# A change to a kernel

A Trainium2 kernel in raw Bass. Each change is traced through the code before it is run; then its result is given, and at the end why.

## The inputs

From the reference program:

~~~python
D_MODEL = 1024
BATCH = 1
SEQ = 512
DEPTH = 1
DEC_BATCH = 8
DEC_SEQ = 16
PAST_LEN = 1024
CHUNK = 64
CONV_W = 4
LRU_WIDTH = 1024
LRU_HEADS = 8
LRU_BLOCK = LRU_WIDTH // LRU_HEADS
LRU_C = 8.0
D_INNER = 2 * D_MODEL
SSD_HEAD_DIM = 64
SSD_HEADS = D_INNER // SSD_HEAD_DIM
SSD_GROUPS = 4
HEADS_PER_GROUP = SSD_HEADS // SSD_GROUPS
D_STATE = 128
SSD_CONV_DIM = D_INNER + 2 * SSD_GROUPS * D_STATE
N_BRANCH = 2
FFN_DIM = 2816
EPS = 1e-6
IN_COLS = 2 * LRU_WIDTH + D_INNER + SSD_CONV_DIM + SSD_HEADS + N_BRANCH * D_MODEL
kernel_name = 'hybrid_rglru_ssd_macaron_stream_step'
~~~

The reference program's inputs, by name, type and shape:

~~~text
x_prompt: float32 [1, 512, 1024]
x_sample: float32 [8, 16, 1024]
state_lru_conv: float32 [1, 8, 3, 1024]
state_lru_h: float32 [1, 8, 1024]
state_ssd_conv: float32 [1, 8, 3, 3072]
state_ssd_h: float32 [1, 8, 32, 64, 128]
norm_ffn1_g: float32 [1, 1024]
ffn1_w_up: float32 [1, 1024, 5632]
ffn1_w_down: float32 [1, 2816, 1024]
norm_mix_g: float32 [1, 1024]
w_in: float32 [1, 1024, 9248]
b_gate: float32 [1, 2048]
lru_conv_w: float32 [1, 4, 1024]
lru_conv_b: float32 [1, 1024]
lru_w_rg: float32 [1, 8, 128, 128]
lru_b_rg: float32 [1, 1024]
lru_w_ig: float32 [1, 8, 128, 128]
lru_b_ig: float32 [1, 1024]
lru_lambda: float32 [1, 1024]
ssd_conv_w: float32 [1, 4, 3072]
ssd_conv_b: float32 [1, 3072]
ssd_dt_bias: float32 [1, 32]
ssd_A_log: float32 [1, 32]
ssd_D: float32 [1, 32]
ssd_norm_g: float32 [1, 2048]
w_br_lru: float32 [1, 1024, 1024]
w_br_ssd: float32 [1, 2048, 1024]
w_out: float32 [1, 1024, 1024]
norm_ffn2_g: float32 [1, 1024]
ffn2_w_up: float32 [1, 1024, 5632]
ffn2_w_down: float32 [1, 2816, 1024]
norm_final_g: float32 [1024]
~~~

## The kernel

This version passes the check below. Parts that the changes do not touch are left out, as marked.

~~~python
from contextlib import ExitStack
import concourse.bass as bass
from concourse import mybir
F32 = mybir.dt.float32
F32R = mybir.dt.float32r
ACT = mybir.ActivationFunctionType
ALU = mybir.AluOpType
P = 128
D_MODEL = 1024
SEQ, DEC_B, DEC_L = 512, 8, 16
TOK = SEQ + DEC_B * DEC_L
HALF = TOK // 2
KT = D_MODEL // P
NT = TOK // P
FFN = 2816
FFN_GROUPS = [8, 8, 6]
HEADS, HD, NS = 32, 64, 128
GROUPS, HPG = 4, 8
PAIRS = HPG // 2
D_INNER = 2048
CONV_TILES = KT + 24
COL_GATE, COL_Z, COL_XBC, COL_DT, COL_MIX = 1024, 2048, 4096, 7168, 7200
HIST = 3
EXT_P = HIST + SEQ
EXT = EXT_P + DEC_B * (HIST + DEC_L)
TAIL = HIST * (1 + DEC_B)
# ... lines 27 to 31 left out
PRE_OUTS = 2 + 2 * NT
U_FFN1, O_FFN1 = 0, PRE_OUTS
U_LRU, O_LRU = U_FFN1 + FFN_UNITS, O_FFN1 + FFN_UNITS
U_DT, O_DT = U_LRU + 2 * KT, O_LRU + 2 * KT
# ... lines 36 to 43 stand in the diff
O_TAIL, TAIL_OUTS = O_MRG + KT, 5
U_OUT, O_OUT = U_MRG + KT, O_TAIL + TAIL_OUTS
U_FFN2, O_FFN2 = U_OUT + KT, O_OUT + KT
U_END, O_FIN = U_FFN2 + FFN_UNITS, O_FFN2 + FFN_UNITS
# ... lines 48 to 54 stand in the diff
LA = 8
SA_BT, SA_L, SA_ES = 1, 2, 3
SA = 3
SV_CBM, SV_XD, SV_XDD, SV_G, SV_T1, SV_T2, SV_H0, SV_H1, SV_Y = range(1, 10)
SV, SV_Y_LAST = 9, 7
SV_GRP = 4 * SV + SV_Y_LAST
SP_XT, SP_CB, SP_SEG, SP_YD, SP_E, SP_YO, SP_ST = range(1, 8)
SP, SP_GRP = 7, 4 * 7 + 6
# ... lines 63 to 72 stand in the diff
def halves(ap):
    return ap.rearrange("p (h c) -> p h c", h=2)
def sampled(ap):
    return ap.rearrange("p (b c) -> p b c", b=DEC_B)
def layer(nc, x_prompt, x_sample, state_lru_conv, state_lru_h, state_ssd_conv, state_ssd_h,
# ... lines 78 to 83 left out
    ctx = ExitStack()
    with ctx:
        def sb(stack, name, shape, dt=F32):
            return stack.enter_context(nc.sbuf_tensor(name, shape, dt))
        s = {n: ctx.enter_context(nc.semaphore(n)) for n in SEMAPHORES}
        resid = sb(ctx, "resid", [P, KT, TOK])
        act_hi = sb(ctx, "act_hi", [P, KT, TOK], F32R)
        act_lo = sb(ctx, "act_lo", [P, KT, TOK], F32R)
# ... lines 92 to 94 left out
        ident = sb(ctx, "ident", [P, P])
        ones = sb(ctx, "ones", [P, P])
        le_mask = sb(ctx, "le_mask", [P, 2, P])
        gt_mask = sb(ctx, "gt_mask", [P, 2, P])
        gt_r = sb(ctx, "gt_r", [P, 2, P], F32R)
        seq_mask = sb(ctx, "seq_mask", [P, DEC_B])
# ... lines 101 to 107 stand in the diff
        head_vec = sb(ctx, "head_vec", [HEADS, 4])
        eps_col = sb(ctx, "eps_col", [P, 1])
        squares = sb(ctx, "squares", [P, 2, TOK])
        rstd = sb(ctx, "rstd", [P, TOK])
        rtmp = sb(ctx, "rtmp", [P, TOK])
        rvar = sb(ctx, "rvar", [P, TOK])
# ... lines 114 to 157 left out
        e_g = sb(mix, "e_g", [HPG, TOK])
        d_g = sb(mix, "d_g", [HPG, 1])
        eq = sb(mix, "eq", [P, PAIRS * (DEC_B + 1)])
# ... lines 161 to 166 stand in the diff
            cbm = sb(sc, "cbm", [P, P])
            b_tok = sb(sc, "b_tok", [P, P])
            xd = sb(sc, "xd", [P, HPG, HD])
            xdd = sb(sc, "xdd", [P, HPG, HD])
# ... lines 171 to 180 stand in the diff
        mix.close()
        pu = [ctx.enter_context(nc.psum_tensor(f"pu{i}", [P, 2, 512], F32)) for i in range(2)]
        pn = [ctx.enter_context(nc.psum_tensor(f"pn{i}", [P, 2, 512], F32)) for i in range(2)]
        x_spill = nc.dram_tensor("x_spill", [P, KT * TOK], F32, kind="Internal").ap()
# ... lines 185 to 194 left out
        h_src = state_ssd_h[0].rearrange("b (q two) p n -> q (two p) b n", two=2)
        h_dst = ssd_h_s[0].rearrange("b (q two) p n -> q (two p) b n", two=2)
        hp_dst = ssd_h_p[0, 0].rearrange("(q two) p n -> (two p) q n", two=2)
        def ffn_plan(u, o, ci):
            for gi, n in enumerate(FFN_GROUPS):
                yield gi, n, u, o, ci, u + 2 * n, o + 2 * n
                u, o, ci = u + 2 * n + KT, o + 2 * n + KT, ci + n
        block = ctx.enter_context(nc.Block())
        @block.sync
        def _(sp):
            def load(k, base, per, i, src, nk=KT, wide=False):
                side = (base + k) % 2
                if not (isinstance(i, int) and base + per * i + k < 2):
                    sp.wait_ge(s["w_lo_done"], per * i + (base + k - 1))
                dst = w_raw[:, side, 0:nk, :]
                if wide:
                    dst = w_raw[:, side, :, :].rearrange("p (k two) c -> p k (two c)", two=2)
# ... lines 212 to 229 left out
            for t in range(NT):
                src = x_prompt[0, t * P:(t + 1) * P, :] if t < NT - 1 else x_sample.rearrange("b l d -> (b l) d")
# ... lines 232 to 237 left out
            with sp.Fori(0, GROUPS) as g:
# ... lines 239 to 247 left out
                for r in range(4):
                    src = w_br_ssd[0][bass.ds(g * 512, 512), 256 * r:256 * (r + 1)].rearrange("(k p) c -> p k c", p=P)
# ... lines 250 to 262 left out
            for t in range(NT):
                sp.wait_ge(s["out_free"], O_FIN + t + 1)
                dst = y_prompt[0, t * P:(t + 1) * P, :] if t < NT - 1 else y_sample.rearrange("b l d -> (b l) d")
# ... lines 266 to 270 left out
        def _(pool):
# ... lines 272 to 300 left out
            pool.dma_start(x_spill, resid[:, :, :].rearrange("p k t -> p (k t)")).then_inc(s["spill"], 16)
            pool.memset(ext[:, 0:HIST], 0.0).then_inc(s["hist_in"], 1)
            pool.memset(acc_ssd[:, 0, :], 0.0).then_inc(s["htail_in"], 1)
            pool.memset(acc_ssd[:, 1:KT, :], 0.0).then_inc(s["acc_zero"], 1)
# ... lines 305 to 311 stand in the diff
                dst = tail[:, bass.ds(c, 1), :].rearrange("p o w -> p (o w)")
                pool.tensor_copy(dst[:, 0:HIST], ext[:, SEQ:EXT_P]).then_inc(s["tail_in"], 1)
                src = ext[:, EXT_P:EXT].rearrange("p (b c) -> p b c", b=DEC_B)[:, :, DEC_L:DEC_L + HIST]
                pool.tensor_copy(dst[:, HIST:TAIL].rearrange("p (b w) -> p b w", b=DEC_B), src).then_inc(s["tail_in"], 1)
# ... lines 316 to 322 left out
            def lru_tails(j):
                pool.wait_ge(s["lru_v"], j * LV + LV_SCAN)
                dst = h_tail[:, bass.ds(j, 1), :].rearrange("p o b -> p (o b)")
# ... lines 326 to 336 left out
            with pool.Fori(0, GROUPS) as g:
                pool.wait_ge(s["out_free"], g * GRP_OUTS + O_GRP)
                pool.dma_start(e_g[:, :], e_spill[bass.ds(g * HPG, HPG), :]).then_inc(s["eg_in"], 16)
                with nc.allow_non_contiguous_dma(reason="one number per head"):
                    pool.dma_start(d_g[:, :], ssd_D[0, bass.ds(g * HPG, HPG)].rearrange("(h o) -> h o", o=1)).then_inc(s["eg_in"], 16)
# ... lines 342 to 349 stand in the diff
                    c = g * PAIRS + (KT + q) if q < PAIRS else g + (KT + 16 + 4 * (q - PAIRS))
                    history(n, c)
                    last_rows(n, c)
                for t in range(NT):
                    if t > 0:
                        pool.wait_ge(s["ssd_p"], g * SP_GRP + (SP * (t - 1) + SP_SEG))
                    le = le_mask[:, t // (NT - 1), :].unsqueeze(1).to_broadcast([P, HPG, P])
                    for part, dst in ((da_hr, m_hi), (da_lo, m_lo)):
                        col = part[:, t, bass.ds(g * HPG, HPG)]
                        if part is da_hr:
# ... lines 360 to 371 stand in the diff
            pool.wait_ge(s["out_free"], O_TAIL)
            pool.dma_start(x_res[:, :, :].rearrange("p k t -> p (k t)"), x_spill).then_inc(s["reload"], 16)
            pool.wait_ge(s["out_free"], O_TAIL + TAIL_OUTS)
            pool.dma_start(lru_conv_p[0, 0], tail_rows[0:HIST, 0:D_MODEL]).then_inc(s["tails_out"], 16)
            pool.dma_start(ssd_conv_p[0, 0], tail_rows[0:HIST, D_MODEL:]).then_inc(s["tails_out"], 16)
            pool.dma_start(lru_conv_s[0].rearrange("b w c -> (b w) c"), tail_rows[HIST:TAIL, 0:D_MODEL]).then_inc(s["tails_out"], 16)
            pool.dma_start(ssd_conv_s[0].rearrange("b w c -> (b w) c"), tail_rows[HIST:TAIL, D_MODEL:]).then_inc(s["tails_out"], 16)
# ... lines 379 to 384 left out
        def _(pe):
# ... lines 386 to 399 left out
            def unit(ub, ob, per_u, per_o, i, hi, lo, nk=KT, ready=None):
                pe.wait_ge(s["w_lo_done"], i * per_u + (ub + 1))
                open_out(i * per_o + ob)
                products(out(ob), ub % 2, [(t, t) for t in range(nk)], hi, lo, ready)
            def norm_sum(sq_end):
                pe.wait_ge(s["sq_added"], sq_end)
                for h in range(2):
# ... lines 407 to 416 stand in the diff
                            unit(uu + k, ou + k, 2, 2, i, act_hi, act_lo,
                                 ready=cut if gi == 0 and k == 0 else None)
                    def hidden(k):
                        if k >= n - 2:
                            pe.wait_ge(s["ff_lo"], cc + (k + 1))
                    with pe.Fori(0, KT // 2) as i:
                        for k in range(2):
                            unit(ud + k, od + k, 2, 2, i, h_hi, h_lo, n, ready=hidden if k == 0 else None)
# ... lines 425 to 440 left out
            pe.transpose(pu[1][:, 0, 0:P], vec_rows[:, 0, :], ident[:, :]).then_inc(s["gates_mm"], 1)
            pe.transpose(pu[1][:, 0, P:P + V_SET1], vec_rows[0:V_SET1, 1, :], ident[0:V_SET1, 0:V_SET1])
            for c in range(KT):
# ... lines 444 to 455 stand in the diff
                    for h in range(2):
                        ins = pe.matmul(pn[w][:, h, 0:HALF], w_gates[:, w, :], xc[:, h * HALF:(h + 1) * HALF],
# ... lines 458 to 474 left out
            with pe.Fori(0, GROUPS) as g:
                def grp_unit(k, nk=KT):
                    unit(U_GRP + k, O_GRP + k, GRP_UNITS, GRP_OUTS, g, act_hi, act_lo)
                def sv(t, step):
                    pe.wait_ge(s["ssd_v"], g * SV_GRP + (SV * t + step))
                def scores(t):
                    tile = slice(t * P, (t + 1) * P)
                    if t == 0:
                        pe.wait_ge(s["xb_out"], g * 6 + 6)
                    else:
                        sv(t - 1, SV_T2)
                    for q in range(PAIRS):
                        ins = pe.transpose(pn[0][:, 0, q * P:(q + 1) * P], xf[:, q, tile], ident[:, :])
                    ins.then_inc(s["ssd_p"], 1)
                    pe.transpose(pn[0][:, 1, 0:P], xf[:, PAIRS, tile], ident[:, :])
                    pe.matmul(pn[0][:, 1, P:2 * P], xf[:, PAIRS, tile], xf[:, PAIRS + 1, tile],
                              start=True, stop=True).then_inc(s["ssd_p"], 1)
                    pe.wait_ge(s["m_built"], g * (2 * NT) + (2 * t + 2))
                    if t == 0:
                        pe.wait_ge(s["eq_cp"], g + 1)
                    elif t < NT - 1:
                        sv(t - 1, SV_H1)
                    else:
                        pe.wait_ge(s["hp_cp"], g + 1)
                    for b in range(2):
                        for part, m in enumerate((m_hi, m_lo)):
                            ins = pe.matmul(pn[1][:, b, :], gt_r[:, t // (NT - 1), :],
                                            m[:, 4 * b:4 * b + 4, :].rearrange("p h l -> p (h l)"),
                                            start=(part == 0), stop=(part == 1))
                    ins.then_inc(s["ssd_p"], 1)
                def inner(t):
                    sv(t, SV_G)
                    for h in range(HPG):
                        r = HD * (h % 2)
                        ins = pe.matmul(pn[0][r:r + HD, 0, (h // 2) * P:(h // 2 + 1) * P], xd[:, h, :], lmat[:, h, :],
                                        start=True, stop=True)
                    ins.then_inc(s["ssd_p"], 1)
                    for q in range(PAIRS):
                        ins = pe.matmul(pn[1][:, 0, q * P:(q + 1) * P], sel[:, q, :], e_g[:, t * P:(t + 1) * P],
                                        start=True, stop=True)
                    ins.then_inc(s["ssd_p"], 1)
                def gate_unit(f):
                    unit(U_GRP + UG_MIX + f, O_GRP + OG_MIX[f], GRP_UNITS, GRP_OUTS, g, act_hi, act_lo)
# ... lines 518 to 528 left out
                for t in range(NT - 1):
# ... lines 530 to 541 left out
                    ins.then_inc(s["ssd_p"], 1)
                    pe.matmul(pn[1][:, 1, :], b_tok[:, :], xdd[:, :, :].rearrange("p h d -> p (h d)"),
                              start=True, stop=True).then_inc(s["ssd_p"], 1)
                sv(NT - 2, SV_H1)
                for q in range(PAIRS):
# ... lines 547 to 563 stand in the diff
                        for b in range(DEC_B):
# ... lines 565 to 572 stand in the diff
                        q = 2 * qq + a
                        for b in range(2):
                            ins = pe.matmul(pu[o % 2][:, b, :], xdd[:, 2 * q:2 * q + 2, :].rearrange("p h d -> p (h d)"),
# ... lines 576 to 583 stand in the diff
                    for m in range(2):
# ... lines 585 to 591 stand in the diff
                    unit(U_MRG + m, O_MRG + m, 2, 2, i, yl_hi, yl_lo,
                         ready=(lambda t: pe.wait_ge(s["yl_lo_done"], t + 1)) if m == 0 else None)
# ... lines 594 to 601 left out
            for b in range(KT):
                ins = pe.transpose(pu[o % 2][0:1 + DEC_B, b // 4, (b % 4) * P:(b % 4 + 1) * P], h_tail[:, b, :], ident[:, :])
            ins.then_inc(s["out_ready"], 1)
            with pe.Fori(0, KT // 2) as i:
# ... lines 606 to 612 stand in the diff
                open_out(o)
                for k in range(KT):
                    ins = pe.transpose(pu[o % 2][:, k // 4, (k % 4) * P:(k % 4 + 1) * P], resid[:, k, t * P:(t + 1) * P], ident[:, :])
                ins.then_inc(s["out_ready"], 1)
        @block.scalar
        def _(act):
            def cut_weights(u, per, i):
                side = u % 2
                act.wait_ge(s[f"w_in{side}"], i * (8 * per) + 16 * (u // 2 + 1))
                act.activation(w_hi[:, side, :, :], w_raw[:, side, :, :], ACT.Copy).then_inc(s["w_hi_done"], 1)
            def take(u, o, per_u, per_o, i, ahead=True):
# ... lines 624 to 646 stand in the diff
                        act.activation(halves(ff_t[:, :]), out(ou), ACT.Tanh, scale=0.5).then_inc(s["ff_th"], 1)
                        take(uu + 1, ou + 1, 2, 2, i)
                        act.wait_ge(s["out_free"], i * 2 + (ou + 2))
                        act.activation(feature_tile(h_hi, i), ff_h[:, :], ACT.Copy).then_inc(s["ff_hi"], 1)
                    last = final and gi == len(FFN_GROUPS) - 1
                    with act.Fori(0, KT // 2 - (1 if last else 0)) as i:
                        for k in range(2):
                            take(ud + k, od + k, 2, 2, i)
                            if gi == len(FFN_GROUPS) - 1 and not final:
                                act.wait_ge(s["out_free"], i * 2 + (od + k + 1))
                                square_tile(i * 2 + (SQ_MIX + k), k, feature_tile(resid, i * 2 + k))
# ... lines 658 to 680 left out
            act.activation(lam_t[:, 1, :], lam_t[:, 0, :], ACT.Exp, scale=-1.0).then_inc(s["start_a"], 1)
            act.wait_ge(s["start_v"], 2)
            act.activation(lam_t[:, 3, :], lam_t[:, 2, :], ACT.Ln).then_inc(s["start_a"], 1)
# ... lines 684 to 692 stand in the diff
                act.activation(ext[:, HIST + HALF:EXT_P], pu[o % 2][:, 1, 0:SEQ - HALF], ACT.Copy).then_inc(s["ext_in"], 1)
                act.activation(ext[:, EXT_P:EXT].rearrange("p (b c) -> p b c", b=DEC_B)[:, :, HIST:],
                               sampled(pu[o % 2][:, 1, SEQ - HALF:HALF]), ACT.Copy).then_inc(s["ext_in"], 1)
# ... lines 696 to 741 left out
            with act.Fori(0, GROUPS) as g:
# ... lines 743 to 747 left out
                def gate(f):
                    m, kind = divmod(f, 2)
                    o = O_GRP + OG_MIX[f]
                    take(U_GRP + UG_MIX + f, o, GRP_UNITS, GRP_OUTS, g)
                    act.wait_ge(s["out_free"], g * GRP_OUTS + o)
                    if f > 0:
                        act.wait_ge(s["gate_out"], g * 64 + 16 * f)
                    act.activation(halves(gate_buf[f]), out(o), ACT.Tanh, scale=0.5,
                                   bias=v(g * 2 + (V_BG + kind * KT + m))).then_inc(s["gate_th"], 1)
                def gate_store(f):
                    m, kind = divmod(f, 2)
                    act.wait_ge(s["out_free"], g * GRP_OUTS + (O_GRP + OG_MIX[f] + 1))
                    act.dma_start(gate_spill[bass.ds(g * 2 + m, 1), :, kind * TOK:(kind + 1) * TOK].rearrange(
                        "o p t -> p (o t)"), gate_buf[f]).then_inc(s["gate_out"], 16)
# ... lines 762 to 768 left out
                for t in range(NT):
                    act.wait_ge(s["ssd_p"], g * SP_GRP + (SP * t + SP_CB))
                    act.activation(b_tok[:, :], pn[0][:, 1, 0:P], ACT.Copy).then_inc(s["ssd_a"], 1)
                    act.wait_ge(s["ssd_p"], g * SP_GRP + (SP * t + SP_SEG))
                    act.activation(lmat[:, :, :].rearrange("p (b h) l -> p b (h l)", b=2), pn[1][:, :, :],
                                   ACT.Exp).then_inc(s["ssd_a"], 1)
                    if t < NT - 2:
# ... lines 776 to 783 stand in the diff
                        act.dma_start(hp_dst[:, bass.ds(g * PAIRS, PAIRS), :], hp_rows[:, :, :]).then_inc(s["hp_out"], 16)
                for qq in range(2):
# ... lines 786 to 802 stand in the diff
                    take(U_GRP + UG_BR + r, O_GRP + OG_BR + 2 * r + 1, GRP_UNITS, GRP_OUTS, g)
                act.wait_ge(s["gate_out"], g * 64 + 64)
            act.wait_ge(s["out_free"], O_MRG)
            for k in range(KT):
                act.activation(yl_hi[:, k, :], resid[:, k, :], ACT.Copy).then_inc(s["yl_hi_done"], 1)
            with act.Fori(0, KT // 2) as i:
                for m in range(2):
                    take(U_MRG + m, O_MRG + m, 2, 2, i)
                    act.wait_ge(s["mg_v"], i * 2 + (m + 3))
                    act.activation(feature_tile(act_hi, i * 2 + m), feature_tile(resid, i * 2 + m),
                                   ACT.Copy).then_inc(s["mh_done"], 1)
            with act.Fori(0, KT // 2) as i:
                for k in range(2):
# ... lines 816 to 822 stand in the diff
                    act.wait_ge(s["fin_a"], 2 * t - 1)
                act.activation(y_sq, pu[(O_FIN + t) % 2][:, :, :], ACT.Square,
# ... lines 825 to 828 left out
        def _(dve):
            def stt(dst, a, scalar, b, op0, op1):
                return dve.scalar_tensor_tensor(out=dst, in0=a, scalar=scalar, in1=b, op0=op0, op1=op1)
            def cut_weights(u, per, i):
                side = u % 2
# ... lines 834 to 839 left out
                dve.wait_ge(s["out_ready"], i * per_o + (o + 1))
# ... lines 841 to 851 stand in the diff
                    dve.wait_ge(s["rs_step"], n * 4 + j)
                dve.wait_ge(s["rs_act"], n * 2 + 1)
                step(1, dve.tensor_scalar(halves(var), pn[0][:, :, 0:HALF], -0.5 * scale, -0.5 * EPS, ALU.mult, ALU.add))
                dve.wait_ge(s["rs_act"], n * 2 + 2)
                step(2, dve.tensor_tensor(t, var, r, ALU.mult))
# ... lines 857 to 874 stand in the diff
                        dve.wait_ge(s["ff_th"], i + (cc + 1))
                        stt(halves(ff_a[:, :]), halves(ff_t[:, :]), 1.0, out(ou), ALU.add, ALU.mult).then_inc(s["out_free"], 1)
                        take(uu + 1, ou + 1, 2, 2, i)
                        dve.wait_ge(s["out_free"], i * 2 + (ou + 1))
                        dve.tensor_tensor(halves(ff_h[:, :]), halves(ff_a[:, :]), out(ou + 1), ALU.mult).then_inc(s["out_free"], 1)
                        dve.wait_ge(s["ff_hi"], i + (cc + 1))
                        dve.tensor_tensor(feature_tile(h_lo, i), ff_h[:, :], feature_tile(h_hi, i).bitcast(F32),
                                          ALU.subtract).then_inc(s["ff_lo"], 1)
                    last = final and gi == len(FFN_GROUPS) - 1
                    def down(i, k, ahead=True):
                        take(ud + k, od + k, 2, 2, i, ahead)
                        r = halves(feature_tile(resid, i * 2 + k))
                        stt(r, out(od + k), 0.25, r, ALU.mult, ALU.add).then_inc(s["out_free"], 1)
                        if gi == len(FFN_GROUPS) - 1 and not final:
                            add_square(i * 2 + (SQ_MIX + k), k)
                    if gi == len(FFN_GROUPS) - 1 and not final:
                        clear_sum(1)
                    with dve.Fori(0, KT // 2 - (1 if last else 0)) as i:
                        for k in range(2):
                            down(i, k)
                    if last:
                        for k in range(2):
                            down(KT // 2 - 1, k, False)
# ... lines 898 to 905 left out
            for o in range(2 * NT):
                dve.wait_ge(s["out_ready"], o + 1)
# ... lines 908 to 914 stand in the diff
            lt = [lam_t[:, k, :] for k in range(8)]
# ... lines 916 to 926 left out
            for n, (a, b) in enumerate(((V_SCW, V_SCB + 24), (V_BR, V_BI + KT), (V_SNG, V_BG + 2 * KT))):
                chained("start_v", 0, dve.tensor_scalar(vec[:, a:b], vec[:, a:b], 0.5, None, ALU.mult), 10 + n)
# ... lines 929 to 936 stand in the diff
                es_ = ext[:, EXT_P:EXT].rearrange("p (b c) -> p b c", b=DEC_B)
                dp, ds = dst[:, 0:SEQ], sampled(dst[:, SEQ:TOK])
                dve.tensor_scalar(dp, ext[:, 0:SEQ], v(w), v(bias), ALU.mult, ALU.add).then_inc(s["out_free"], 1)
                dve.tensor_scalar(ds, es_[:, :, 0:DEC_L], v(w), v(bias), ALU.mult, ALU.add).then_inc(s["conv"], 1)
# ... lines 941 to 951 left out
            def lru_head(j, last=False):
# ... lines 953 to 956 left out
                def done(ins):
                    ins.then_inc(s["lru_v"], 1)
# ... lines 959 to 991 left out
            dve.tensor_scalar(halves(dt_x[:, :]), out(O_DT)[0:HEADS], head_vec[:, 0:1], None, ALU.add).then_inc(s["out_free"], 1)
# ... lines 993 to 1012 left out
            with dve.Fori(0, GROUPS) as g:
                def done(ins):
                    ins.then_inc(s["ssd_v"], 1)
# ... lines 1016 to 1019 left out
                def sv(t, step):
                    dve.wait_ge(s["ssd_v"], g * SV_GRP + (SV * t + step))
# ... lines 1022 to 1028 left out
                def gate(f):
                    take(U_GRP + UG_MIX + f, O_GRP + OG_MIX[f], GRP_UNITS, GRP_OUTS, g)
                    dve.wait_ge(s["gate_th"], g * 4 + (f + 1))
                    dve.tensor_scalar(gate_buf[f], gate_buf[f], 1.0, None, ALU.add).then_inc(s["out_free"], 1)
# ... lines 1033 to 1041 left out
                for t in range(NT):
# ... lines 1043 to 1051 left out
                    done(dve.tensor_tensor(lmat[:, :, :], lmat[:, :, :], cbm[:, :].unsqueeze(1).to_broadcast([P, HPG, P]), ALU.mult))
                    if t < NT - 2:
                        silu_z(t + 1)
# ... lines 1055 to 1083 stand in the diff
                    if t < NT - 1:
                        done(dve.tensor_tensor(ht[:, :, :], ht[:, :, :], per_head(e_tot[:, t, bass.ds(g * HPG, HPG)]), ALU.mult))
                        sv(t, SV_H0)
                        sp_(t, SP_ST)
                        hv = ht[:, :, :].rearrange("p h d -> p (h d)")
                        done(dve.tensor_tensor(hv, hv, pn[1][:, 1, :], ALU.add))
                    for q in range(PAIRS):
                        c = q * (DEC_B + 1) + DEC_B
                        ins = stt(xf[:, q, tile], xf[:, q, tile], eq[:, c:c + 1], y_t[:, q, :], ALU.mult, ALU.add)
                    done(ins)
                    if t == NT - 2:
# ... lines 1095 to 1107 stand in the diff
                    for m in range(2):
                        o = O_GRP + OG_BR + 2 * r + m
# ... lines 1110 to 1113 left out
                        dve.tensor_tensor(acc, acc, out(o), ALU.add).then_inc(s["out_free"], 1)
# ... lines 1115 to 1118 left out
                dve.tensor_tensor(yl_lo[:, k, :], resid[:, k, :], yl_hi[:, k, :].bitcast(F32), ALU.subtract).then_inc(s["yl_lo_done"], 1)
# ... lines 1120 to 1124 left out
                    dve.tensor_tensor(m_b[:, :], gates[:, m, TOK:], feature_tile(acc_ssd, i * 2 + m), ALU.mult).then_inc(s["mg_b"], 1)
                    take(U_MRG + m, O_MRG + m, 2, 2, i)
                    dve.tensor_tensor(halves(m_a[:, :]), halves(gates[:, m, 0:TOK]), out(O_MRG + m), ALU.mult).then_inc(s["out_free"], 1)
                    dve.wait_ge(s["out_free"], i * 2 + (O_MRG + m + 1))
                    dve.wait_ge(s["mg_b"], i * 2 + (m + 1))
                    dve.tensor_tensor(feature_tile(resid, i * 2 + m), m_a[:, :], m_b[:, :], ALU.add).then_inc(s["mg_v"], 1)
# ... lines 1131 to 1133 left out
            for a in range(5):
                o = O_TAIL + a
                dve.wait_ge(s["out_ready"], o + 1)
                dst, rows_ = (tail_rows[:, a * D_MODEL:(a + 1) * D_MODEL], TAIL) if a < 4 else (htail_rows[:, :], 1 + DEC_B)
                dve.tensor_copy(dst.rearrange("p (b c) -> p b c", b=2), pu[o % 2][0:rows_, :, :]).then_inc(s["out_free"], 1)
# ... lines 1139 to 1141 left out
            with dve.Fori(0, KT // 2) as i:
                for k in range(2):
                    take(U_OUT + k, O_OUT + k, 2, 2, i)
# ... lines 1145 to 1151 stand in the diff
                dve.wait_ge(s["fin_a"], 2 * t + 1)
                chained("fin_v", 6 * t, dve.tensor_scalar(f[1], f[0], 1.0 / D_MODEL, EPS, ALU.mult, ALU.add), 1)
# ... lines 1154 to 1182 left out
    for i, shape in enumerate(_OUTS):
# ... lines 1184 to 1187 left out
~~~

## The check

Each version is built for the chip and then run in the instruction-level simulator with its race detector on. The run must end, and the outputs must be finite and agree with the reference within bounds. A version can fail by a data race, a semaphore race, a deadlock, NaN or inf, wrong values, a read of memory that it has not written, or a refusal by the build. The simulator fills memory that was never written with NaN and refuses most reads of bytes that still belong to an earlier tile.

## Change 1, to the kernel above

~~~diff
--- before.py
+++ after.py
@@ -36,8 +36,8 @@
 GRP_UNITS, GRP_OUTS = 18, 30
 UG_Z, UG_MIX, UG_BR = 6, 10, 14
 OG_Z = 6
-OG_MIX = (10, 15, 20, 21)
-OG_OLD, OG_NEW = (11, 16), (13, 18)
+OG_MIX = (10, 13, 20, 21)
+OG_OLD, OG_NEW = (11, 14), (16, 18)
 OG_BR = 22
 U_GRP, O_GRP = U_DT + 1, O_DT + 1
 U_MRG, O_MRG = U_GRP + GROUPS * GRP_UNITS, O_GRP + GROUPS * GRP_OUTS
@@ -48,7 +48,9 @@
 V_SCW, V_SCB, V_LCB = 0, 96, 120
 V_LCW, V_BR, V_BI, V_LAM, V_NF1, V_NMIX, V_NF2, V_SNG, V_BG = (128 + x for x in (0, 32, 40, 48, 56, 64, 72, 80, 96))
 V_SET1 = 112
-SQ_FFN1, SQ_MIX, SQ_GRP, SQ_FFN2 = 0, KT, 2 * KT, 2 * KT + GROUPS * PAIRS
+SQG = PAIRS + 1
+SQ_FFN1, SQ_MIX, SQ_GRP, SQ_FFN2 = 0, KT, 2 * KT, 2 * KT + GROUPS * SQG
+XN_FFN1, XN_MIX, XN_GRP, XN_FFN2 = 0, KT, 2 * KT, 2 * KT + GROUPS * PAIRS
 LV_P, LV_Q, LV_LA, LV_IX, LV_V, LV_U0, LV_AH, LV_U1, LV_A0, LV_SCAN, LV_Y = range(1, 12)
 LV = 11
 LA_G2, LA_TR, LA_TI, LA_TG, LA_A, LA_T2, LA_A2, LA_SQ = range(1, 9)
@@ -63,10 +65,10 @@
 DT_V, DT_A = 16, 8
 N_PARAMS, N_CONST = 17, 18
 SEMAPHORES = """const xin0 xin1 xin2 xin3 xin4 params w_in0 w_in1 w_hi_done w_lo_done out_ready out_free
-sq_clear sq_done sq_added sq_summed rs_act rs_step xn_done xh_done xl_done ff_th ff_hi ff_lo start_v start_a
+sq_clear sq_done sq_part sq_added sq_summed rs_act rs_step xn_done xh_done xl_done ff_th ff_hi ff_lo start_v start_a
 hist_in ext_in conv tail_in wg_in gates_mm lru_v lru_a htail_in spill e_out eg_in
 dt_v dt_a dt_p gtr xb_th xb_out z_th z_out eq_mm eq_cp m_built ht_zero ssd_p ssd_a ssd_v bseq
-h0_in hs_step hs_out hp_mm hp_cp hp_out yz acc_zero gate_th gate_out gate_in0 gate_in1 mg_b mg_v yl_hi_done yl_lo_done
+h0_in0 h0_in1 hs_step hs_out hp_mm hp_cp hp_out yz acc_zero gate_th gate_out gate_in0 gate_in1 mg_b mg_v yl_hi_done yl_lo_done
 mh_done ml_done reload tails_out gfin fin_a fin_v y_dma""".split()
 def feature_tile(buf, i):
     return buf[:, bass.ds(i, 1), :].rearrange("p o n -> p (o n)")
@@ -101,7 +103,6 @@
         sel = sb(ctx, "sel", [HPG, PAIRS, P])
         vec = sb(ctx, "vec", [P, 240])
         lru_c = sb(ctx, "lru_c", [P, KT])
-        hist = sb(ctx, "hist", [P, CONV_TILES, DEC_B * HIST])
         tail = sb(ctx, "tail", [P, CONV_TILES, TAIL])
         h0_lru = sb(ctx, "h0_lru", [P, KT, DEC_B])
         h_tail = sb(ctx, "h_tail", [P, KT, 1 + DEC_B])
@@ -161,6 +162,8 @@
         xf = sb(mix, "xf", [P, PAIRS + 2, TOK])
         sz = sb(mix, "sz", [P, PAIRS, TOK])
         with ExitStack() as sc:
+            h0_b = sb(sc, "h0_b", [P, 2, DEC_B, NS])
+        with ExitStack() as sc:
             m_hi = sb(sc, "m_hi", [P, HPG, P], F32R)
             m_lo = sb(sc, "m_lo", [P, HPG, P], F32R)
             lmat = sb(sc, "lmat", [P, HPG, P])
@@ -171,10 +174,11 @@
             ht = sb(sc, "ht", [P, HPG, HD])
             hp_rows = sb(sc, "hp_rows", [P, PAIRS, NS])
             b_seq = sb(sc, "b_seq", [P, DEC_B, NS])
-            h0 = sb(sc, "h0", [P, 2, DEC_B, NS])
+            h0_a = sb(sc, "h0_a", [P, 2, DEC_B, NS])
             h0_t = sb(sc, "h0_t", [P, 2, DEC_B, NS])
-        es = rvar[:, 0:512]
-        y_t = squares[:, 0, 0:512].rearrange("p (q l) -> p q l", q=PAIRS)
+            es = sb(sc, "es", [P, PAIRS * P])
+            y_t = sb(sc, "y_t", [P, PAIRS, P])
+        h0 = (h0_a, h0_b)
         with ExitStack() as sc:
             yn_hi = sb(sc, "yn_hi", [P, PAIRS, TOK], F32R)
             yn_lo = sb(sc, "yn_lo", [P, PAIRS, TOK], F32R)
@@ -305,7 +309,7 @@
             def history(n, c):
                 pool.wait_ge(s["conv"], n * 7 + 1)
                 dst = ext[:, EXT_P:EXT].rearrange("p (b c) -> p b c", b=DEC_B)[:, :, 0:HIST]
-                src = hist[:, bass.ds(c, 1), :].rearrange("p o (b w) -> p (o b) w", b=DEC_B)
+                src = tail[:, bass.ds(c, 1), HIST:TAIL].rearrange("p o (b w) -> p (o b) w", b=DEC_B)
                 pool.tensor_copy(dst, src).then_inc(s["hist_in"], 1)
             def last_rows(n, c):
                 pool.wait_ge(s["ext_in"], n * 3 + 3)
@@ -342,8 +346,8 @@
                 pool.memset(ht[:, :, :], 0.0).then_inc(s["ht_zero"], 1)
                 def load_state(qq):
                     for a in range(2):
-                        pool.dma_start(h0[:, a, :, :], h_src[bass.ds(g * PAIRS + (2 * qq + a), 1)].rearrange(
-                            "o r b n -> r (o b) n")).then_inc(s["h0_in"], 16)
+                        pool.dma_start(h0[qq][:, a, :, :], h_src[bass.ds(g * PAIRS + (2 * qq + a), 1)].rearrange(
+                            "o r b n -> r (o b) n")).then_inc(s[f"h0_in{qq}"], 16)
                 load_state(0)
                 for q in range(PAIRS + 2):
                     n = g * 6 + (KT + q)
@@ -360,12 +364,12 @@
                             col = col.bitcast(F32)
                         pool.tensor_tensor(dst[:, :, :], col.unsqueeze(2).to_broadcast([P, HPG, P]), le,
                                            ALU.mult).then_inc(s["m_built"], 1)
+                pool.wait_ge(s["ssd_p"], g * SP_GRP + (SP * (NT - 1) + SP_SEG))
+                load_state(1)
                 pool.wait_ge(s["ssd_a"], g * (SA * NT) + (SA * (NT - 1) + SA_BT))
                 pool.tensor_tensor(b_seq[:, :, :], b_tok[:, :].unsqueeze(1).to_broadcast([P, DEC_B, NS]),
                                    seq_mask[:, :].unsqueeze(2).to_broadcast([P, DEC_B, NS]),
                                    ALU.mult).then_inc(s["bseq"], 1)
-                pool.wait_ge(s["hs_out"], g * 64 + 32)
-                load_state(1)
                 pool.wait_ge(s["hs_out"], g * 64 + 64)
                 pool.wait_ge(s["hp_out"], g * 16 + 16)
                 pool.wait_ge(s["gate_out"], g * 64 + 48)
@@ -407,10 +411,10 @@
                     ins = pe.matmul(pn[0][:, h, 0:HALF], ones[:, :], rvar[:, h * HALF:(h + 1) * HALF],
                                     start=True, stop=True)
                 ins.then_inc(s["sq_summed"], 1)
-            def ffn(u, o, ci, sq0):
+            def ffn(u, o, ci, sq0, xn0):
                 norm_sum(sq0 + KT)
                 def cut(k):
-                    pe.wait_ge(s["xl_done"], sq0 + (k + 1))
+                    pe.wait_ge(s["xl_done"], xn0 + (k + 1))
                 for gi, n, uu, ou, cc, ud, od in ffn_plan(u, o, ci):
                     with pe.Fori(0, n) as i:
                         for k in range(2):
@@ -444,12 +448,12 @@
                 ins = pe.transpose(pu[1][:, 1, c * DEC_B:(c + 1) * DEC_B], h0_rows[:, c * P:(c + 1) * P],
                                    ident[0:DEC_B, 0:DEC_B])
             ins.then_inc(s["out_ready"], 1)
-            ffn(U_FFN1, O_FFN1, 0, SQ_FFN1)
+            ffn(U_FFN1, O_FFN1, 0, SQ_FFN1, XN_FFN1)
             norm_sum(SQ_MIX + KT)
             with pe.Fori(0, KT) as j:
                 for k in range(2):
                     unit(U_LRU + k, O_LRU + k, 2, 2, j, act_hi, act_lo,
-                         ready=(lambda t: pe.wait_ge(s["xl_done"], SQ_MIX + t + 1)) if k == 0 else None)
+                         ready=(lambda t: pe.wait_ge(s["xl_done"], XN_MIX + t + 1)) if k == 0 else None)
                 pe.wait_ge(s["wg_in"], j * 32 + 32)
                 pe.wait_ge(s["conv"], j * 7 + 8)
                 for w in range(2):
@@ -547,17 +551,15 @@
                     ins = pe.transpose(pn[1][:, 1, q * P:(q + 1) * P],
                                        ht[:, 2 * q:2 * q + 2, :].rearrange("n a b -> n (a b)"), ident[:, :])
                 ins.then_inc(s["hp_mm"], 1)
-                scores(NT - 1)
-                inner(NT - 1)
-                pe.wait_ge(s["bseq"], g + 1)
-                for qq in range(2):
-                    pe.wait_ge(s["h0_in"], g * 64 + 32 * (qq + 1))
+                def old_states(qq):
+                    pe.wait_ge(s[f"h0_in{qq}"], g * 32 + 32)
                     for a in range(2):
                         o = O_GRP + OG_OLD[qq] + a
                         open_out(g * GRP_OUTS + o)
                         for b in range(DEC_B):
-                            ins = pe.transpose(pu[o % 2][:, b // 4, (b % 4) * P:(b % 4 + 1) * P], h0[:, a, b, :], ident[:, :])
+                            ins = pe.transpose(pu[o % 2][:, b // 4, (b % 4) * P:(b % 4 + 1) * P], h0[qq][:, a, b, :], ident[:, :])
                         ins.then_inc(s["out_ready"], 1)
+                def from_states(qq):
                     for a in range(2):
                         q = 2 * qq + a
                         pe.wait_ge(s["out_free"], g * GRP_OUTS + (O_GRP + OG_OLD[qq] + a + 1))
@@ -565,8 +567,8 @@
                             c = SEQ + b * DEC_L
                             ins = pe.matmul(pn[0][:, 1, q * P + b * DEC_L:q * P + (b + 1) * DEC_L], h0_t[:, a, b, :],
                                             xf[:, PAIRS + 1, c:c + DEC_L], start=True, stop=True)
-                    if qq == 1:
-                        ins.then_inc(s["ssd_p"], 1)
+                    return ins
+                def new_states(qq):
                     for a in range(2):
                         o = O_GRP + OG_NEW[qq] + a
                         open_out(g * GRP_OUTS + o)
@@ -576,8 +578,18 @@
                                             b_seq[:, 4 * b:4 * b + 4, :].rearrange("p b n -> p (b n)"),
                                             start=True, stop=True)
                         ins.then_inc(s["out_ready"], 1)
-                    gate_unit(1 + qq)
-                norm_sum(g * PAIRS + (SQ_GRP + PAIRS))
+                scores(NT - 1)
+                old_states(0)
+                gate_unit(1)
+                inner(NT - 1)
+                from_states(0)
+                old_states(1)
+                pe.wait_ge(s["bseq"], g + 1)
+                new_states(0)
+                from_states(1).then_inc(s["ssd_p"], 1)
+                new_states(1)
+                gate_unit(2)
+                norm_sum(g * SQG + (SQ_GRP + SQG))
                 gate_unit(3)
                 for r in range(4):
                     pe.wait_ge(s["w_lo_done"], g * GRP_UNITS + (U_GRP + UG_BR + r + 1))
@@ -585,7 +597,7 @@
                         o = O_GRP + OG_BR + 2 * r + m
                         open_out(g * GRP_OUTS + o)
                         products(out(o), (U_GRP + UG_BR + r) % 2, [(k, 2 * k + m) for k in range(PAIRS)], yn_hi, yn_lo,
-                                 ready=(lambda k: pe.wait_ge(s["xl_done"], g * PAIRS + (SQ_GRP + k + 1)))
+                                 ready=(lambda k: pe.wait_ge(s["xl_done"], g * PAIRS + (XN_GRP + k + 1)))
                                  if r == 0 and m == 0 else None)
             with pe.Fori(0, KT // 2) as i:
                 for m in range(2):
@@ -606,7 +618,7 @@
                 for k in range(2):
                     unit(U_OUT + k, O_OUT + k, 2, 2, i, act_hi, act_lo,
                          ready=(lambda t: pe.wait_ge(s["ml_done"], t + 1)) if k == 0 else None)
-            ffn(U_FFN2, O_FFN2, 22, SQ_FFN2)
+            ffn(U_FFN2, O_FFN2, 22, SQ_FFN2, XN_FFN2)
             pe.wait_ge(s["out_free"], O_FIN)
             for t in range(NT):
                 o = O_FIN + t
@@ -624,23 +636,23 @@
                 act.wait_ge(s["out_ready"], i * per_o + (o + 1))
                 if ahead:
                     cut_weights(u + 2, per_u, i)
-            def square_tile(sq, side, src):
+            def square_tile(sq, side, src, dst=None):
                 if not (isinstance(sq, int) and sq < 2):
                     act.wait_ge(s["sq_added"], sq - 1)
-                act.activation(squares[:, side, :], src, ACT.Square).then_inc(s["sq_done"], 1)
+                act.activation(dst or squares[:, side, 0:src.shape[1]], src, ACT.Square).then_inc(s["sq_done"], 1)
             def norm_rstd(n, scale):
                 act.wait_ge(s["sq_summed"], n + 1)
                 act.activation(halves(rtmp[:, :]), pn[0][:, :, 0:HALF], ACT.Ln, scale=scale,
                                bias=eps_col[:, 0:1]).then_inc(s["rs_act"], 1)
                 act.wait_ge(s["rs_act"], n * 2 + 1)
                 act.activation(rstd[:, :], rtmp[:, :], ACT.Exp, scale=-0.5).then_inc(s["rs_act"], 1)
-            def norm_cut(sq0, count, hi):
+            def norm_cut(xn0, count, hi):
                 for k in range(count):
-                    act.wait_ge(s["xn_done"], sq0 + (k + 1))
+                    act.wait_ge(s["xn_done"], xn0 + (k + 1))
                     act.activation(hi[:, k, :], squares[:, k % 2, :], ACT.Copy).then_inc(s["xh_done"], 1)
-            def ffn(u, o, ci, n_norm, sq0, final):
+            def ffn(u, o, ci, n_norm, xn0, final):
                 norm_rstd(n_norm, 1.0 / D_MODEL)
-                norm_cut(sq0, KT, act_hi)
+                norm_cut(xn0, KT, act_hi)
                 for gi, n, uu, ou, cc, ud, od in ffn_plan(u, o, ci):
                     with act.Fori(0, n) as i:
                         take(uu, ou, 2, 2, i)
@@ -684,9 +696,9 @@
             act.wait_ge(s["out_free"], 2 * NT)
             for k in range(KT):
                 square_tile(SQ_FFN1 + k, k % 2, resid[:, k, :])
-            ffn(U_FFN1, O_FFN1, 0, 0, SQ_FFN1, False)
+            ffn(U_FFN1, O_FFN1, 0, 0, XN_FFN1, False)
             norm_rstd(1, 1.0 / D_MODEL)
-            norm_cut(SQ_MIX, KT, act_hi)
+            norm_cut(XN_MIX, KT, act_hi)
             def to_ext(o, per_o, i, n):
                 act.wait_ge(s["hist_in"], n + 2)
                 act.activation(ext[:, HIST:HIST + HALF], pu[o % 2][:, 0, 0:HALF], ACT.Copy).then_inc(s["ext_in"], 1)
@@ -776,8 +788,14 @@
                         silu_z(t + 1)
                     elif t == NT - 2:
                         gate(0)
+                    else:
+                        for k in range(PAIRS):
+                            act.wait_ge(s["yz"], g * SQG + (k + 1))
+                            square_tile(g * SQG + (SQ_GRP + k), k % 2, xf[:, k, 0:SEQ])
+                        gate(1)
+                        gate_store(1)
                     act.wait_ge(s["ssd_p"], g * SP_GRP + (SP * t + SP_E))
-                    act.activation(es, pn[1][:, 0, :], ACT.Copy).then_inc(s["ssd_a"], 1)
+                    act.activation(es[:, :], pn[1][:, 0, :], ACT.Copy).then_inc(s["ssd_a"], 1)
                     if t == NT - 2:
                         gate_store(0)
                         act.wait_ge(s["hp_cp"], g + 1)
@@ -786,17 +804,14 @@
                     for a in range(2):
                         act.wait_ge(s["out_free"], g * GRP_OUTS + (O_GRP + OG_NEW[qq] + a + 1))
                         act.dma_start(h_dst[bass.ds(g * PAIRS + (2 * qq + a), 1)].rearrange("o r b n -> r (o b) n"),
-                                      h0[:, a, :, :]).then_inc(s["hs_out"], 16)
-                    if qq == 0:
-                        gate(1)
-                        gate_store(1)
-                for k in range(PAIRS):
-                    act.wait_ge(s["yz"], g * PAIRS + (k + 1))
-                    square_tile(g * PAIRS + (SQ_GRP + k), k % 2, xf[:, k, :])
+                                      h0[qq][:, a, :, :]).then_inc(s["hs_out"], 16)
+                act.wait_ge(s["yz"], g * SQG + SQG)
+                square_tile(g * SQG + (SQ_GRP + PAIRS), 0, xf[:, 0:PAIRS, SEQ:TOK],
+                            squares[:, 0, 0:PAIRS * P].rearrange("p (q c) -> p q c", q=PAIRS))
                 gate(2)
                 gate_store(2)
                 norm_rstd(g + 2, 0.25 / 512)
-                norm_cut(g * PAIRS + SQ_GRP, PAIRS, yn_hi)
+                norm_cut(g * PAIRS + XN_GRP, PAIRS, yn_hi)
                 gate(3)
                 gate_store(3)
                 for r in range(4):
@@ -816,7 +831,7 @@
                     take(U_OUT + k, O_OUT + k, 2, 2, i)
                     act.wait_ge(s["out_free"], i * 2 + (O_OUT + k + 1))
                     square_tile(i * 2 + (SQ_FFN2 + k), k, feature_tile(resid, i * 2 + k))
-            ffn(U_FFN2, O_FFN2, 22, 2 + GROUPS, SQ_FFN2, True)
+            ffn(U_FFN2, O_FFN2, 22, 2 + GROUPS, XN_FFN2, True)
             for t in range(NT):
                 act.wait_ge(s["out_ready"], O_FIN + t + 1)
                 if t:
@@ -841,11 +856,11 @@
             def clear_sum(n):
                 dve.memset(rvar[:, :], 0.0).then_inc(s["sq_clear"], 1)
                 dve.wait_ge(s["sq_clear"], n + 1)
-            def add_square(sq, side):
+            def add_square(sq, side, n=TOK):
                 dve.wait_ge(s["sq_done"], sq + 1)
-                dve.tensor_tensor(rvar[:, :], rvar[:, :], squares[:, side, :], ALU.add).then_inc(s["sq_added"], 1)
+                dve.tensor_tensor(rvar[:, 0:n], rvar[:, 0:n], squares[:, side, 0:n], ALU.add).then_inc(s["sq_added"], 1)
                 dve.wait_ge(s["sq_added"], sq + 1)
-            def norm(n, sq0, src, count, scale, gain, hi, lo):
+            def norm(n, xn0, src, count, scale, gain, hi, lo):
                 var, r, t = rvar[:, :], rstd[:, :], rtmp[:, :]
                 def step(j, ins):
                     ins.then_inc(s["rs_step"], 1)
@@ -857,18 +872,18 @@
                 step(3, dve.tensor_tensor(t, t, r, ALU.mult))
                 step(4, stt(r, t, 1.5, r, ALU.add, ALU.mult))
                 def rest(k):
-                    dve.wait_ge(s["xh_done"], sq0 + (k + 1))
+                    dve.wait_ge(s["xh_done"], xn0 + (k + 1))
                     dve.tensor_tensor(lo[:, k, :], squares[:, k % 2, :], hi[:, k, :].bitcast(F32),
                                       ALU.subtract).then_inc(s["xl_done"], 1)
                 for k in range(count):
                     if k >= 2:
                         rest(k - 2)
-                        dve.wait_ge(s["xl_done"], sq0 + (k - 1))
+                        dve.wait_ge(s["xl_done"], xn0 + (k - 1))
                     stt(squares[:, k % 2, :], src[:, k, :], v(gain(k)), r, ALU.mult, ALU.mult).then_inc(s["xn_done"], 1)
                 for k in range(count - 2, count):
                     rest(k)
-            def ffn(u, o, ci, n_norm, sq0, gain, final):
-                norm(n_norm, sq0, resid, KT, 1.0 / D_MODEL, lambda k: gain + k, act_hi, act_lo)
+            def ffn(u, o, ci, n_norm, xn0, gain, final):
+                norm(n_norm, xn0, resid, KT, 1.0 / D_MODEL, lambda k: gain + k, act_hi, act_lo)
                 for gi, n, uu, ou, cc, ud, od in ffn_plan(u, o, ci):
                     with dve.Fori(0, n) as i:
                         take(uu, ou, 2, 2, i)
@@ -908,7 +923,8 @@
                 dve.tensor_copy(resid[:, 4 * (o % 2):4 * (o % 2) + 4, (o // 2) * P:(o // 2 + 1) * P],
                                 pu[o % 2][:, 0, :].rearrange("p (k t) -> p k t", k=4)).then_inc(s["out_free"], 1)
             dve.wait_ge(s["out_ready"], 2 * NT + 1)
-            dve.tensor_copy(hist[:, :, :].rearrange("p (b c) w -> p b (c w)", b=2), pu[0][:, :, 0:384]).then_inc(s["out_free"], 1)
+            dve.tensor_copy(tail[:, :, HIST:TAIL].rearrange("p (b c) w -> p b c w", b=2),
+                            pu[0][:, :, 0:384].rearrange("p b (c w) -> p b c w", c=16)).then_inc(s["out_free"], 1)
             dve.wait_ge(s["out_ready"], 2 * NT + 2)
             chained("start_v", 0, dve.tensor_copy(vec[:, :], pu[1][:, 0, 0:240]), 1)
             dve.tensor_copy(h0_lru[:, :, :].rearrange("p k b -> p (k b)"), pu[1][:, 1, 0:KT * DEC_B]).then_inc(s["out_free"], 1)
@@ -929,8 +945,8 @@
             clear_sum(0)
             for k in range(KT):
                 add_square(SQ_FFN1 + k, k % 2)
-            ffn(U_FFN1, O_FFN1, 0, 0, SQ_FFN1, V_NF1, False)
-            norm(1, SQ_MIX, resid, KT, 1.0 / D_MODEL, lambda k: V_NMIX + k, act_hi, act_lo)
+            ffn(U_FFN1, O_FFN1, 0, 0, XN_FFN1, V_NF1, False)
+            norm(1, XN_MIX, resid, KT, 1.0 / D_MODEL, lambda k: V_NMIX + k, act_hi, act_lo)
             dve.wait_ge(s["spill"], 16)
             def convolve(dst, n, per_o, i, o, w, step, bias):
                 dve.wait_ge(s["ext_in"], n * 3 + 3)
@@ -1055,29 +1071,42 @@
                     elif t == NT - 2:
                         gate(0)
                     else:
-                        for qq in range(2):
+                        def old_states(qq):
                             for a in range(2):
                                 o = O_GRP + OG_OLD[qq] + a
                                 dve.wait_ge(s["out_ready"], g * GRP_OUTS + (o + 1))
                                 dve.tensor_copy(h0_t[:, a, :, :].rearrange("p (c b) n -> p c (b n)", c=2),
                                                 pu[o % 2][:, :, :]).then_inc(s["out_free"], 1)
+                        def decay_states(qq):
                             for a in range(2):
                                 q = 2 * qq + a
                                 dec = eq[:, q * (DEC_B + 1):q * (DEC_B + 1) + DEC_B]
-                                dve.tensor_tensor(h0[:, a, :, :], h0[:, a, :, :],
+                                dve.tensor_tensor(h0[qq][:, a, :, :], h0[qq][:, a, :, :],
                                                   dec.unsqueeze(2).to_broadcast([P, DEC_B, NS]), ALU.mult).then_inc(s["hs_step"], 1)
+                        def new_states(qq):
                             for a in range(2):
                                 o = O_GRP + OG_NEW[qq] + a
                                 dve.wait_ge(s["out_ready"], g * GRP_OUTS + (o + 1))
                                 dve.wait_ge(s["hs_step"], g * 4 + (2 * qq + a + 1))
-                                hv = h0[:, a, :, :].rearrange("p (c b) n -> p c (b n)", c=2)
+                                hv = h0[qq][:, a, :, :].rearrange("p (c b) n -> p c (b n)", c=2)
                                 dve.tensor_tensor(hv, hv, pu[o % 2][:, :, :], ALU.add).then_inc(s["out_free"], 1)
-                            if qq == 0:
-                                gate(1)
+                        old_states(0)
+                        decay_states(0)
+                        sv(NT - 2, SV_Y)
+                        for q in range(PAIRS):
+                            dve.tensor_tensor(xf[:, q, 0:SEQ], xf[:, q, 0:SEQ], sz[:, q, 0:SEQ], ALU.mult).then_inc(s["yz"], 1)
+                        clear_sum(g + 2)
+                        for q in range(PAIRS):
+                            add_square(g * SQG + (SQ_GRP + q), q % 2, SEQ)
+                        gate(1)
+                        old_states(1)
+                        new_states(0)
+                        decay_states(1)
+                        new_states(1)
                     sp_(t, SP_YO)
                     sa(t, SA_ES)
-                    yv = y_t.rearrange("p q l -> p (q l)")
-                    done(dve.tensor_tensor(yv, pn[0][:, 1, :], es, ALU.mult))
+                    yv = y_t[:, :, :].rearrange("p q l -> p (q l)")
+                    done(dve.tensor_tensor(yv, pn[0][:, 1, :], es[:, :], ALU.mult))
                     sv(t, SV_T1)
                     done(dve.tensor_tensor(yv, yv, pn[0][:, 0, :], ALU.add))
                     sv(t, SV_T2)
@@ -1095,13 +1124,19 @@
                         dve.wait_ge(s["hp_mm"], g + 1)
                         dve.tensor_copy(hp_rows[:, :, :].rearrange("p q n -> p (q n)"), pn[1][:, 1, :]).then_inc(s["hp_cp"], 1)
                 sv(NT - 1, SV_Y_LAST)
+                ys = xf[:, 0:PAIRS, SEQ:TOK]
+                dve.tensor_tensor(ys, ys, sz[:, :, SEQ:TOK], ALU.mult).then_inc(s["yz"], 1)
+                dve.wait_ge(s["sq_done"], g * SQG + (SQ_GRP + SQG))
+                sampled_sum = rvar[:, SEQ:TOK]
                 for q in range(PAIRS):
-                    dve.tensor_tensor(xf[:, q, :], xf[:, q, :], sz[:, q, :], ALU.mult).then_inc(s["yz"], 1)
-                clear_sum(g + 2)
-                for q in range(PAIRS):
-                    add_square(g * PAIRS + (SQ_GRP + q), q % 2)
+                    ins = dve.tensor_tensor(sampled_sum, sampled_sum, squares[:, 0, q * P:(q + 1) * P], ALU.add)
+                    if q < PAIRS - 1:
+                        ins.then_inc(s["sq_part"], 1)
+                        dve.wait_ge(s["sq_part"], g * (PAIRS - 1) + (q + 1))
+                    else:
+                        ins.then_inc(s["sq_added"], 1)
                 gate(2)
-                norm(g + 2, g * PAIRS + SQ_GRP, xf, PAIRS, 0.25 / 512, lambda k: g * PAIRS + (V_SNG + k), yn_hi, yn_lo)
+                norm(g + 2, g * PAIRS + XN_GRP, xf, PAIRS, 0.25 / 512, lambda k: g * PAIRS + (V_SNG + k), yn_hi, yn_lo)
                 gate(3)
                 dve.wait_ge(s["acc_zero"], 1)
                 for r in range(4):
@@ -1145,7 +1180,7 @@
                     stt(halves(feature_tile(resid, i * 2 + k)), out(O_OUT + k), 0.5,
                         halves(feature_tile(x_res, i * 2 + k)), ALU.mult, ALU.add).then_inc(s["out_free"], 1)
                     add_square(i * 2 + (SQ_FFN2 + k), k)
-            ffn(U_FFN2, O_FFN2, 22, 2 + GROUPS, SQ_FFN2, V_NF2, True)
+            ffn(U_FFN2, O_FFN2, 22, 2 + GROUPS, XN_FFN2, V_NF2, True)
             dve.wait_ge(s["gfin"], 16)
             for t in range(NT):
                 f = [fin[:, k, t:t + 1] for k in range(8)]
~~~

### Trace

1. The hunks, in order.
- Constants: `OG_MIX`, `OG_OLD`, `OG_NEW` renumbered. `SQG = PAIRS + 1` is added, and the `XN_*` bases are split from `SQ_*`.
- Semaphores: `sq_part` added, `h0_in` split into `h0_in0` and `h0_in1`.
- SBUF: `hist` removed. `h0_b` gets its own ExitStack. `h0` becomes `h0_a`, and `es` and `y_t` become tensors.
- Pool: `history` reads `tail`, `load_state` picks `h0[qq]`, and `load_state(1)` moves before `b_seq`.
- PE: the last tile is reordered into `old_states`, `from_states` and `new_states`; `norm_sum` gets a new count.
- ACT: prompt squares and `gate(1)` move into the last tile, and one sampled square is added. The stores read `h0[qq]`.
- DVE: the initial history goes into `tail`, `add_square` takes a width, the last tile is reordered, and a sampled sum runs through `sq_part`.

2. Output numbers. PE's group order is 11,12 (`old_states(0)`), 13 (gate 1), 14,15 (`old_states(1)`), 16,17, 18,19, then 20 and 21. DVE consumes `old_states(0)`, `gate(1)`, `old_states(1)`, `new_states(0)`, `new_states(1)`, `gate(2)`: the same order. ACT's `gate(1)` waits for `out_free` at 13, which DVE's copies of 11 and 12 supply. The numbering closes.

3. Can the last tile deadlock? PE's `inner(4)` waits for `SV_G`, which DVE does before `old_states(0)`. DVE's prompt squares need ACT, which has passed `SA_L` and is waiting for `yz`. ACT then takes gate 13, which PE issues before `inner`. `gate_store(1)` waits for DVE's `gate(1)`, which waits only for `gate_th`. `old_states(1)` on PE follows `inner` and `from_states(0)`. `h0_in1` needs Pool's `load_state(1)`, whose wait is SP_SEG of t=4: 28+3 = 31 in g=0, already given by `scores`. `bseq` follows on Pool. Each wait has an earlier producer, so no cycle appears.

4. Square counts. In group 0 ACT uses 16..19 for the prompt and 20 for the samples. For 20 it waits for `sq_added` of 19, so tile 18, the last user of side 0, has been added. DVE adds four, then waits for `sq_done` of 21. Three partial adds use `sq_part`, 3 per group, and the fourth raises `sq_added` to 21. `norm_sum` waits for 16+5 = 21. Group 3 ends at 36, which equals `SQ_FFN2` = 16+20. `xn_done` counts 16+4*4 = 32 = `XN_FFN2`. `clear_sum` zeroes columns 512..639 before the sampled sum. These agree.

5. Is `xf` overwritten too early by the prompt product? It covers columns 0:512 after `sv(NT - 2, SV_Y)`, count 36, so tile 3's final `stt` is done. PE then reads only columns 512:640, or tiles 4 and 5 of `xf`. This closes. The last square's operands are [P,4,128] on both sides, legal for SBUF to SBUF.

6. `hist` into `tail`. DVE writes `tail[:, :, 3:27]`, 32 tiles of 24 columns, from two banks of 16 by 24. `history` reads tile c and `last_rows` overwrites it after `ext_in` n*3+3; ACT's `to_ext` is itself behind `hist_in` n+2. So the read precedes the overwrite, and both have the same 8-by-3 order.

7. `h0_t` reuse: DVE's `old_states(1)` waits for outputs 14 and 15, which PE signals after `from_states(0)`. The Trainium skill states that matmuls start and complete in program order, so the read has ended. `decay_states(0)` writes `h0_a` only after the transposes of 11 and 12 signalled. `b_seq` and `xdd` are read by `new_states` as before. PSUM: `from_states(0)` writes `pn[0][:, 1]` after `inner` passed `SV_G`, which follows `SV_CBM` and ACT's `b_tok` copy, so that bank has been drained.

8. SBUF placement. `h0_b` is 2*8*128*4 = 8192 bytes at the base where the next `sc` starts, because its stack is closed at once. From that base `m_hi` is 0..4096, `m_lo` ..8192, `lmat` ..12288, `cbm` ..12800, `b_tok` ..13312, `xd` ..15360, `xdd` ..17408, `ht` ..19456, `hp_rows` ..21504, `b_seq` ..25600; `h0_a`, `h0_t`, `es` and `y_t` lie above. `h0_b` therefore covers exactly `m_hi` and `m_lo`. `load_state(1)` waits for SP_SEG of the last tile, when PE has finished reading both, so that overlay is guarded. Growth is 4096-3072 bytes, small; the total cannot be formed.

9. A third tenant shares the base: `with ExitStack() as sc: yn_hi = ...`. `yn_hi` is 4*640*4 = 10240 bytes at 0..10240, and `yn_lo` is 10240..20480. So `yn_hi[:, 0:4, :]` lies over all of `h0_b`. The old `h0`, at 25600, was above both. Is the last use of `h0_b` ordered before ACT's `norm_cut(..., yn_hi)`?

10. The last use is `act.dma_start(h_dst[...], h0[qq][:, a, :, :]).then_inc(s["hs_out"], 16)` with qq=1, a DMA that reads `h0_b`. Its completion is `hs_out` g*64+64. The only printed waiter is Pool: `pool.wait_ge(s["hs_out"], g * 64 + 64)`. After it Pool waits for `hp_out` and `gate_out` and goes to the next group, signalling nobody in this one.

11. Could ACT learn of it another way? After issuing the stores ACT waits for `yz` (DVE), squares, and runs `gate(2)`, which waits for `gate_out` g*64+32. That is `gate_store(1)`, which was issued in tile 4, before the `h0_b` stores. Even with DMAs of one queue taken in order it says nothing of a later store. `gate_store(2)` comes after them on the queue, but its completion, 48, is awaited only in `gate(3)`, after `norm_cut`. `norm_rstd` waits for `sq_summed`, from PE after `sq_added`, from DVE; DVE waits for `sq_done` and `out_ready`. `xn_done` is DVE's also. None descends from `hs_out`. ACT's program order gives only that the DMA was issued; the Trainium skill makes the full semaphore count the proof of completion.

12. The write for g=0: `act.activation(hi[:, k, :], ...)` with k=0 fills bytes 0..2560, inside `h0_b[:, 0]`; k=1 straddles both halves; k=3 overlaps 7680..8192. The two 512 KiB stores may still be reading. This is an unordered read by DMA against a write by ACT, in every group.

13. Remaining places. `hp_rows` under `yn_lo` is followed on ACT's queue by `gate_store(1)`, whose completion `gate(2)` awaits; only the queue's order covers it, as in the passing version. `gate_buf` is defined in lines left out, so its overlap with `squares` cannot be judged.

14. Weighing: counts, numbering and waits hold, so a hang or wrong count is unlikely. The riskiest access is `yn_hi` over `h0_b`, and no printed line closes it. The missing order exists on every schedule, though a late `norm_cut` could hide it from values. The forecast is that the race detector reports a data race between the state store and `norm_cut`.

Verdict before the run: it fails with a data race (chance of passing: 16 in 100).

### Result

The version failed with a data race.

~~~text
RaceCondition: Single-core race (core 0)
WRITE(yn_hi) without proper synchronization with prior op READ(h0_b) that updates hs_out to 48, but this WRITE only waited on hs_out >= 0. The prior op is SDMA packets on HWDGE queue of Activation (qActDynamicHW) engines 0,1,2,3,4,5,6,7,8,9,10,11,12,13,14,15 (#22 on engine 0).
Prior Instruction I-5215 : ACT DMACopy out=[dt.float32@out_9_dram_set:R[Activation_tmp_5213][[128, 128], [262144, 8], [1, 128]], R64[Activation_bcreg1_lo:Activation_bcreg1_hi]] in=[dt.float32@h0_b_set:[[2048, 128], [128, 8], [1, 128]], R64[Activation_bcreg1_lo:Activation_bcreg1_hi]] queue=qActDynamicHW mode=Copy oob_is_err=True cce_op=AluOpType.bypass single_packet=False ant_dge_precooked=True  update:S[hs_out]+=16
Current Instruction I-5272 : ACT Activation wait:S[xn_done]>=R[Activation_tmp_5269] out=[dt.float32r@yn_hi_set:[[2560, 128], [1, 640]]] in=[dt.float32@squares_set:[[1280, 128], [1, 640]], 0, 1, 0] func=ActivationFunctionType.Copy  update:S[xh_done]++1
~~~

## Trying a fix

Steps 9 to 12 of the trace found this fault: I-5215 is ACT's state store that brings `hs_out` to 48, the first store that reads `h0_b` in group 0, and I-5272 is `norm_cut` writing `yn_hi` with `hs_out >= 0`. ACT must await both `h0_b` stores, count g * 64 + 64, before `norm_cut`.

~~~diff
--- before.py
+++ after.py
@@ -812,4 +812,5 @@
                 gate_store(2)
                 norm_rstd(g + 2, 0.25 / 512)
+                act.wait_ge(s["hs_out"], g * 64 + 64)
                 norm_cut(g * PAIRS + XN_GRP, PAIRS, yn_hi)
                 gate(3)
~~~

Four stores of 16 per group give `hs_out` exactly g * 64 + 64, and ACT issued all four before the new wait, so it cannot block on itself. The next increments are ACT's own and come later, so the wait adds no semaphore race. No space changes. `yn_lo` starts above `h0_b`, and DVE writes it only after `xh_done`. What remains is a hidden fault in a later group or in overlays placed by left-out lines. Chance of passing: 82 in 100.

The patched version passed the check.

The run confirms that the `hs_out` wait closes the reported race and that no other fault was hidden behind it in the simulator; the patched version was not run on a chip. The patch cures the fault. It gives up the overlap of the four state stores with `norm_cut`, those of `h0_a` included, since one count covers both. The wait could as well stand before `norm_rstd`.

## Why change 1 failed

The deciding rule, from the Trainium skill's DMA page, is that the full semaphore increment, not the issue, shows a DMA's completion. Before the change, placement protected these lines: `h0` began at 25600, above the end of `yn_lo` at 20480, so no wait was needed. A chip could store corrupted state when `norm_cut` overtakes the reads; not run.

The trace in hindsight. The forecast was right, and steps 9 to 12 decided it. The patched version keeps the overlay and supplies the order that they found missing.

Two side claims are false. Step 3 says DVE's `gate(1)` "waits only for `gate_th`"; its `take` also waits for `out_ready`. Step 11 says 48 "is awaited only in `gate(3)`"; Pool also has `pool.wait_ge(s["gate_out"], g * 64 + 48)`.

The first error does not settle step 13's open `gate_buf` placement, which rests on left-out lines; the pass of the patched version covers that doubt only in the simulator.

To carry over. When a buffer moves to the base of a memory region that several stacks reuse, compute its byte range against every later tenant, and find what proves the full completion, such as a wait, of any DMA still reading it before that tenant's first write.
